# A change to a kernel

A Trainium2 kernel in Tile. Each change is traced through the code before it is run; then its result is given, and at the end why.

## The inputs

From the reference program:

~~~python
D_MODEL = 2048
BATCH = 1
SEQ = 512
DEPTH = 1
DEC_BATCH = 8
DEC_SEQ = 1
PAST_LEN = 2048
PAGE_SIZE = 128
N_META = 16
HG_WIDTH = D_MODEL // 2
AT_WIDTH = D_MODEL - HG_WIDTH
HG_DK = 128
HG_DV = 128
HG_HEADS = HG_WIDTH // HG_DV
HG_KW = HG_HEADS * HG_DK
AT_DQK = 64
AT_DV = 2 * AT_DQK
AT_HEADS = AT_WIDTH // AT_DV
AT_QKW = AT_HEADS * 2 * AT_DQK
N_BUCKETS = 32
MAX_DISTANCE = 128
MAX_EXACT = N_BUCKETS // 2
CHUNK = 64
Q_BLOCK = 128
RMS_EPS = 1e-6
NEG_INF = -1e30
PROJ_WIDTHS = [HG_KW, HG_KW, HG_WIDTH, HG_WIDTH, AT_QKW, AT_QKW, AT_WIDTH, AT_WIDTH]
D_IN = sum(PROJ_WIDTHS)
SPLIT_OFFSETS = [int(v) for v in np.cumsum(PROJ_WIDTHS)[:-1]]
kernel_name = "hymba_hgrn2_diffattn_decode_step"
_drawn_inputs = setup_inputs
def setup_inputs(seed: int = 0) -> dict:
    key = jax.random.key(seed)
    ks = jax.random.split(key, 16)
    n_pages = PAST_LEN // PAGE_SIZE
    n_phys = (5 * DEC_BATCH * n_pages + 3) // 4
    perm = jax.random.permutation(ks[5], n_phys)[:DEC_BATCH * n_pages]
    page_table = perm.reshape(DEC_BATCH, n_pages).astype(jnp.int32)
    f32 = jnp.float32
    return {
        "x_prompt": jax.random.normal(ks[0], (BATCH, SEQ, D_MODEL), f32),
        "x_sample": jax.random.normal(ks[1], (DEC_BATCH, DEC_SEQ, D_MODEL), f32),
        "cache_k": jax.random.normal(ks[2], (DEPTH, n_phys, PAGE_SIZE, AT_HEADS, 2 * AT_DQK), f32),
        "cache_v": jax.random.normal(ks[3], (DEPTH, n_phys, PAGE_SIZE, AT_HEADS, AT_DV), f32),
        "state_hgrn": 0.3 * jax.random.normal(ks[4], (DEPTH, DEC_BATCH, HG_HEADS, HG_DK, HG_DV), f32),
        "page_table": page_table,
        "meta_tokens": jax.random.normal(ks[6], (N_META, D_MODEL), f32),
        "rel_bias": 0.1 * jax.random.normal(ks[7], (N_BUCKETS, AT_HEADS), f32),
        "hgrn_lb": 0.1 * jax.random.normal(ks[8], (DEPTH + 1, HG_KW), f32),
        "norm_g": 1.0 + 0.02 * jax.random.normal(ks[9], (DEPTH, D_MODEL), f32),
        "w_in": jax.random.normal(ks[10], (DEPTH, D_MODEL, D_IN), f32) * D_MODEL ** -0.5,
        "hgrn_norm_g": 1.0 + 0.02 * jax.random.normal(ks[11], (DEPTH, HG_DV), f32),
        "diff_norm_g": 1.0 + 0.02 * jax.random.normal(ks[12], (DEPTH, AT_DV), f32),
        "diff_lambda": 0.1 * jax.random.normal(ks[13], (DEPTH, 4, AT_DQK), f32),
        "w_out": jax.random.normal(ks[14], (DEPTH, D_MODEL, D_MODEL), f32) * D_MODEL ** -0.5,
        "final_norm_g": 1.0 + 0.02 * jax.random.normal(ks[15], (D_MODEL,), f32),
    }
def setup_inputs(seed=0):
    import zlib
    import numpy as np
    out = dict(_drawn_inputs(seed))
    spreads = {}
    factors = {'rel_bias': 2.863,
     'hgrn_norm_g': 6.319,
     'diff_norm_g': 8.0,
     'diff_lambda': 8.0,
     'final_norm_g': 2.722}
    for name, (base, spread) in spreads.items():
        noise = np.random.default_rng([zlib.crc32(name.encode()), seed]).standard_normal(out[name].shape)
        drawn = base * np.exp(spread * noise) if base else spread * noise
        out[name] = __import__('jax').numpy.asarray(drawn.astype(out[name].dtype))
    for name, factor in factors.items():
        out[name] = (out[name] * factor).astype(out[name].dtype)
    return out
~~~

## The kernel

This version passes the check below. Parts that the changes do not touch are left out, as marked.

~~~python
import math
from contextlib import ExitStack
import numpy as np
import concourse.bass as bass
import concourse.tile as tile
from concourse import mybir
from concourse._compat import with_exitstack
F32 = mybir.dt.float32
F32R = mybir.dt.float32r
U32 = mybir.dt.uint32
I32 = mybir.dt.int32
AF = mybir.ActivationFunctionType
ALU = mybir.AluOpType
AX = mybir.AxisListType
P = 128
D = 2048
KC = D // P
# ... lines 18 to 27 stand in the diff
CHUNK = 64
EPS = 1e-6
NEG = -1e30
LAM_INIT = 0.8 - 0.6 * math.exp(-0.3 * 0)
W = 656
def rel_bucket(n):
    n = np.maximum(n, 0)
    nl = np.maximum(n, 16).astype(np.float32)
    large = 16 + (np.log(nl / np.float32(16)) / np.float32(math.log(128 / 16)) * np.float32(16)).astype(np.int32)
    return np.where(n < 16, n, np.minimum(large, 31))
def shape_constants():
# ... lines 39 to 49 stand in the diff
    far = np.full(P, rel_bucket(np.array(129)))
    near = rel_bucket(P - np.arange(P))
    new = np.zeros(P, np.int64)
# ... lines 53 to 60 stand in the diff
    def __init__(self, eng, clock, name):
        self.eng, self.clock, self.name = eng, clock, name
    def __getattr__(self, op):
        f = getattr(self.eng, op)
        def call(*a, **k):
            r = f(*a, **k)
            ap = a[0] if a else k["out"]
            if op == "tensor_reduce":
                ap = a[1]
            n = ap.free_size()
            if self.name == "pe":
# ... lines 72 to 77 stand in the diff
            return r
        return call
# ... lines 80 to 82 left out
def layer_kernel(ctx: ExitStack, tc: tile.TileContext, A):
    nc = tc.nc
    PSUM = bass.MemoryType.PSUM
    cp = ctx.enter_context(tc.tile_pool(name="const", bufs=1))
    big = ctx.enter_context(tc.tile_pool(name="big", bufs=1))
    wp = ctx.enter_context(tc.tile_pool(name="wp", bufs=2))
    mp = ctx.enter_context(tc.tile_pool(name="mp", bufs=1))
    sm = ctx.enter_context(tc.tile_pool(name="sm", bufs=2))
    psd = ctx.enter_context(tc.tile_pool(name="psd", bufs=3, space=PSUM))
    pst = ctx.enter_context(tc.tile_pool(name="pst", bufs=2, space=PSUM))
# ... lines 93 to 101 stand in the diff
        return pst.tile([P, 512], F32, name=name, tag="tp")
    def sc(name):
# ... lines 104 to 140 stand in the diff
    LEAD = 3
    def win(o):
# ... lines 143 to 149 stand in the diff
        blocks.append((f"ak{h}", win(AK + h), hk_))
    for h in range(H):
        blocks.append((f"av{h}", win(AV + h), hk_))
# ... lines 153 to 164 left out
    NB = len(blocks)
    raws, parts, psums = {}, {}, {}
    def load_raw(i):
        b, z = divmod(i, 2)
        if b < NB:
            raws[i] = wp.tile([P, KC // 2, P], F32, name="raw", tag="raw", bufs=3)
            load(out=raws[i], in_=blocks[b][1][z * D // 2:(z + 1) * D // 2, :].rearrange("(k p) n -> p k n", p=P))
    def split(u):
        if u >= NB * NG:
            return
        b, g = divmod(u, NG)
        i, z = divmod(u, NG // 2)
        raw = raws[i][:, z * GK:(z + 1) * GK, :]
        hi = wp.tile([P, GK, P], F32R, name="hi", tag="hi", bufs=4)
        lo = wp.tile([P, GK, P], F32R, name="lo", tag="lo", bufs=4)
        S.copy(hi, raw)
        (V if lo_on_dve(b, g) else G).tensor_tensor(lo, raw, hi.bitcast(F32), op=ALU.subtract)
        parts[u] = (hi, lo)
        if z == NG // 2 - 1:
# ... lines 184 to 239 stand in the diff
    lb = cp.tile([P, H], F32, name="lb")
    lb1 = cp.tile([P, H], F32, name="lb1")
    bm = cp.tile([P, 3, H], F32, name="bm")
    bdec = cp.tile([P, NPG, 2 * H], F32, name="bdec")
# ... lines 244 to 250 stand in the diff
        S.activation(dsum, dsum, AF.Exp)
        V.tensor_tensor(nlam, dsum[:, 1:2], dsum[:, 0:1], op=ALU.subtract)
# ... lines 253 to 259 stand in the diff
        V.tensor_tensor(lbm, lbe[:, 0, :], lbe[:, 1, :], op=ALU.add)
        V.reciprocal(lbm, lbm)
        V.tensor_tensor(lb, lbe[:, 0, :], lbm, op=ALU.mult)
        V.tensor_scalar(lb1, lb, -1.0, 1.0, op0=ALU.mult, op1=ALU.add)
        brow = hw.tile([H, W], F32, name="brow", tag="brow")
        for c0, c1 in ((0, 512), (512, W)):
# ... lines 266 to 268 left out
        load(out=rowd, in_=brow)
# ... lines 270 to 272 left out
        for i in range(3):
            T.matmul(t[:, i * H:(i + 1) * H], oh[:, OF + i * P:OF + (i + 1) * P], relb, start=True, stop=True)
        V.tensor_copy(bm.rearrange("p m h -> p (m h)"), t[:, :3 * H])
        for c in range(2):
# ... lines 277 to 282 stand in the diff
    mid = ctx.enter_context(ExitStack())
    hw = mid.enter_context(tc.tile_pool(name="hw", bufs=1))
    aq = mp.tile([P, H, CQ], F32, name="aq")
    ak = [None] * H
    hgm = [None] * H
    akS = cp.tile([P, NS, H], F32, name="akS")
    avS = cp.tile([P, NS, H], F32, name="avS")
# ... lines 290 to 298 left out
    slot = [0]
    flags = {}
# ... lines 301 to 303 left out
        flags[name] = slot[0]
    def spawn(gen, *after):
        threads.append([gen, list(after), 0])
# ... lines 307 to 318 left out
        return ran
    def fill():
# ... lines 321 to 338 stand in the diff
        while len(loaded) < min(upto, len(steps)):
            kind, s, g = steps[len(loaded)]
            if kind == "k" and g == 0:
                qbs[s] = pg.tile([P, H * P], F32, name="qb", tag="qb")
                load(out=qbs[s], in_=qd[s:s + 1, :].to_broadcast([P, H * P]))
            i = s * NPG + g
            t = pg.tile([P, H * P], F32, name="pgt", tag="pg", bufs=NPB)
# ... lines 346 to 365 stand in the diff
                spawn(softmax_dec(s), "snew")
        else:
# ... lines 368 to 379 stand in the diff
        load_pages(i + 1 + AHEAD)
        return True
# ... lines 382 to 384 left out
        V.tensor_tensor(scp, scp, bdec, op=ALU.add)
# ... lines 386 to 394 left out
        t2 = tp("t_mb")
# ... lines 396 to 402 left out
        t3 = tp("t_sum")
# ... lines 404 to 407 left out
        c1 = cf.rearrange("p (h c) -> p h c", c=2)[:, :, 1]
        V.tensor_scalar(c1, c1, nlam, None, op0=ALU.mult)
# ... lines 410 to 414 left out
        ws[s] = w
# ... lines 416 to 423 left out
    def decode_q():
        for b in range(2):
            qs = hw.tile([NS, 512], F32, name="qs", tag="t3", bufs=2)
# ... lines 427 to 433 stand in the diff
        yield
    def decode_snew():
# ... lines 436 to 446 left out
    def to_tok(src, h, name, tag, dst, dst_s):
        t = tp("t_" + name)
# ... lines 449 to 468 stand in the diff
            sq = hw.tile([P, 512], F32, name="sq", tag="t6")[:, :n]
        S.activation(sq, o, AF.Square)
# ... lines 471 to 474 left out
        S.activation(sq, sq, AF.Exp, scale=-0.5)
        yield
        fill()
        V.scalar_tensor_tensor(o, o, g, sq, op0=ALU.mult, op1=ALU.mult)
    avs = {}
    def attn_head(h):
        av = avs[h]
# ... lines 482 to 505 stand in the diff
    def attn():
        live = {}
        for n in range(4 * H + 3):
            h, j = divmod(n, 4)
            if n < 4 * H and j == 0:
                if f"head{h}" not in flags or flags[f"head{h}"] >= slot[0]:
                    yield f"head{h}"
                head = heads[h]
            i3, i2, i1 = live.get(n - 3), live.get(n - 2), live.get(n - 1)
# ... lines 515 to 523 stand in the diff
                    spawn(norm_chain(aq[:, a["h"], 0:SEQ], SEQ, gat, "ra"), f"attn{a['h']}")
                del live[n - 3]
            if i2:
                a, jj = i2["head"], i2["j"]
                L2 = (jj + 1) * P
                t = tp("t_w")
# ... lines 530 to 576 stand in the diff
        return hw.tile([P, CK], F32, name=n, tag=tag, bufs=bufs)
# ... lines 578 to 612 stand in the diff
        vkm = sm.tile([NM, 2, P], F32, name="vkm", bufs=1)
        S.copy(vkm.rearrange("p a d -> p (a d)"), t[:NM, P:3 * P])
        vtok = hw.tile([P, 4, P], F32, name="hvtok", tag="t5", bufs=2)
        S.copy(vtok.rearrange("p j d -> p (j d)"), vt)
        yield
        sd = pg.tile([P, NS, P], F32, name="sd", tag="pg", bufs=NPB)
        load(out=sd, in_=A["state_hgrn"][0, :, h].rearrange("s k v -> k s v"))
        vb = pg.tile([P, NS, P], F32, name="vb", tag="pg", bufs=NPB)
# ... lines 621 to 627 stand in the diff
        S.copy(ktok.rearrange("p j d -> p (j d)"), kt)
        st = sm.tile([P, P], F32, name="st", tag="st", bufs=5)
        S.copy(st, t[:, 0:P])
        yield f"hq{h}"
# ... lines 632 to 639 stand in the diff
                am, s0, s1, jj = prev
                op = psv.tile([P, 512], F32, name="ho", tag="pv")
                T.matmul(op[:, :P], vtok[:, jj, :], am, start=True, stop=False)
                q0 = jj * P
# ... lines 644 to 652 stand in the diff
            if prev:
                S.copy(o[:, jj * P:(jj + 1) * P], op[:, :P])
            prev = None
# ... lines 656 to 662 stand in the diff
                st = sm.tile([P, P], F32, name="st", tag="st", bufs=5)
                V.scalar_tensor_tensor(st, s1, eb[:, q0 + P - 1:q0 + P], u1[:, :P], op0=ALU.mult, op1=ALU.add)
                prev = (am, s0, s1, j)
            if j == 0:
# ... lines 667 to 676 stand in the diff
                S.copy(oSh[:, h, :], t[:, 0:NS])
            yield
        flag(f"hgrn{h}")
        yield from norm_chain(o[:, 0:SEQ], SEQ, ghg, "rh")
# ... lines 681 to 687 stand in the diff
        flag(name)
        if kind == "aq":
            evac(ps, aq[:, h, :], name)
            if h == H - 1:
                spawn(decode_q(), name)
# ... lines 693 to 699 stand in the diff
        elif kind == "av":
            avs[h] = hw.tile([P, CK], F32, name="av", tag="t0", bufs=1)
# ... lines 702 to 711 left out
        elif kind == "hi":
            hvs[h] = tl("hv", "t3", 2)
            evac(ps, hvs[h], name)
# ... lines 715 to 751 stand in the diff
        for o, g, gs, k0 in ((oSh.rearrange("p h s -> p (h s)"), ghg, gSh, 0), (oSa.rearrange("p s h -> p (s h)"), gat, gSa, H)):
            sq = sm.tile([P, NS * H], F32, name="sqs", bufs=1)
# ... lines 754 to 763 stand in the diff
    QW = D // NQ
# ... lines 765 to 809 left out
    def out_end(p):
# ... lines 811 to 833 left out
        else:
            V.tensor_scalar(xsm[0], xsm[0], r[:NS, 2:3], None, op0=ALU.mult)
            V.tensor_scalar(xsm[1][:, 0:QW], xsm[1][:, 0:QW], r[:NS, 2:3], None, op0=ALU.mult)
            V.scalar_tensor_tensor(xsm[1][:, QW:], xsm[1][:, QW:], r[:NS, 2:3], gl[:NS], op0=ALU.mult, op1=ALU.mult)
# ... lines 838 to 844 stand in the diff
            while any(f"hnorm{h}" not in flags for h in range(H)):
# ... lines 846 to 878 left out
    last = {}
    for ins in list(nc.cur_bb.bb.instructions):
        e = ins.engine
        if e in last:
            tc.add_manual_dep(ins, last[e].name, mybir.DependencyInfo(mybir.DependencyClass.NoSync, mybir.DependencyReason.DATA),
                              reason="order of issue")
        last[e] = ins
# ... lines 886 to 906 left out
~~~

## The check

Each version is built for the chip and then run in the instruction-level simulator with its race detector on. The run must end, and the outputs must be finite and agree with the reference within bounds. A version can fail by a data race, a semaphore race, a deadlock, NaN or inf, wrong values, a read of memory that it has not written, or a refusal by the build. The simulator fills memory that was never written with NaN and refuses most reads of bytes that still belong to an earlier tile. Tile gives a tile its slot at its first write; tiles of one tag take their slots in the order in which the code first writes them, while other ready work may be reordered; a deadlock over slots is found when the kernel is built.

## Change 1, to the kernel above

~~~diff
--- before.py
+++ after.py
@@ -18,10 +18,11 @@
 SEQ = 512
 NS = 8
 NM = 16
+CK = NM + SEQ + NS
+CQ = SEQ + NS
 S0 = SEQ
-M0 = SEQ + NS
-CQ = SEQ + NS
-CK = SEQ + NS + NM
+K0 = NM + SEQ
+NKEY = NM + SEQ
 H = 8
 NPG = 16
 NPHYS = 160
@@ -39,11 +40,11 @@
     ident = np.eye(P, dtype=np.float32)
     t = np.arange(P)
     pair = ((t[:, None] // CHUNK == t[None, :] // CHUNK) & (t[:, None] <= t[None, :])).astype(np.float32)
-    ones = np.ones((P, P), np.float32)
     scan = np.ones((P, CK), np.float32)
-    scan[:, 0:SEQ:CHUNK] = 0.0
-    scan[:, S0:M0 + 1] = 0.0
-    cst = np.concatenate([ident, pair, ones, scan], axis=1)
+    scan[:, 0] = 0.0
+    scan[:, NM:K0:CHUNK] = 0.0
+    scan[:, K0:] = 0.0
+    cst = np.concatenate([ident, pair, scan], axis=1)
     x = np.arange(W)
     dist = 400 - np.where(x < 528, x, x - W)
     strip = np.where(dist >= 0, rel_bucket(dist), 32)
@@ -53,8 +54,6 @@
     cols = np.concatenate([strip, far, near, new])
     oh = (np.arange(33)[:, None] == cols[None, :]).astype(np.float32)
     return cst, oh
-CI, CP_, CO, CS = 0, P, 2 * P, 3 * P
-NCST = 3 * P + CK
 OF = W
 NOH = W + 3 * P
 class Counted:
@@ -72,6 +71,8 @@
                 t = 0.11 if op == "transpose" else n * (1 if ap_dtype(a[1]) == F32R else 4) / 2400 + 0.004
             elif self.name == "dve":
                 t = 0.065 + n / 960 + (0.06 if op in ("scalar_tensor_tensor", "tensor_tensor_reduce") else 0)
+            elif self.name == "act":
+                t = 0.18 + n / 1400
             else:
                 t = 0.0
             self.clock[self.name] += t
@@ -93,9 +94,13 @@
     pss = ctx.enter_context(tc.tile_pool(name="pss", bufs=2, space=PSUM))
     psv = ctx.enter_context(tc.tile_pool(name="psv", bufs=1, space=PSUM))
     dr = ctx.enter_context(tc.tile_pool(name="dr", bufs=1, space=bass.MemoryType.DRAM))
-    clock = {"pe": 0.0, "dve": 0.0}
-    V, S, G, T = Counted(nc.vector, clock, "dve"), nc.scalar, nc.gpsimd, Counted(nc.tensor, clock, "pe")
+    clock = {"pe": 0.0, "dve": 0.0, "act": 0.0}
+    V, G, T = Counted(nc.vector, clock, "dve"), nc.gpsimd, Counted(nc.tensor, clock, "pe")
     load, store = nc.sync.dma_start, nc.scalar.dma_start
+    class Act(Counted):
+        def __getattr__(self, op):
+            return getattr(self.eng, op) if op == "preload_act_table_set" else Counted.__getattr__(self, op)
+    S = Act(nc.scalar, clock, "act")
     EXPLN = "natural_log_exp_and_others"
     S.preload_act_table_set(EXPLN)
     def tp(name):
@@ -104,37 +109,29 @@
         return pss.tile([P, 512], F32, name=name, tag="sc")
     pre = ctx.enter_context(ExitStack())
     hw = pre.enter_context(tc.tile_pool(name="pre", bufs=1))
-    cst = cp.tile([P, NCST], F32, name="cst")
-    x_src = [[(0, P, A["x_prompt"][0, j * P:(j + 1) * P, :])] for j in range(4)]
-    x_src.append([(0, NS, A["x_sample"][:, 0, :]), (NS, NM, A["meta_tokens"])])
-    xn = [P, P, P, P, NS + NM]
-    xs = []
-    for j in (4, 0, 1, 2, 3):
-        t = hw.tile([P, D], F32, name=f"x{j}", tag=f"L{j}")
-        xs.append(t)
-        for (r0, n, s_) in x_src[j]:
-            load(out=t[r0:r0 + n, :], in_=s_)
+    ident = cp.tile([P, P], F32, name="ident")
+    load(out=ident, in_=A["cst"][:, 0:P])
+    xn = [P, P, P, P, NM + NS]
+    xs = [None] * 5
+    def load_x(j):
+        xs[j] = hw.tile([P, D], F32, name=f"x{j}", tag=f"L{j % 4}")
         if j == 4:
-            load(out=cst, in_=A["cst"])
-    xs = xs[1:] + xs[:1]
-    ident = cst[:, CI:CI + P]
-    pairm = cst[:, CP_:CP_ + P].bitcast(U32)
-    ones = cst[:, CO:CO + P]
-    scanm = cst[:, CS:CS + CK]
-    rows = hw.tile([34, P], F32, name="rows", tag="rows")
-    store(out=rows[0:16, :], in_=A["norm_g"][0].rearrange("(k p) -> k p", p=P))
-    store(out=rows[16:32, :], in_=A["hgrn_lb"].rearrange("r (h p) -> (r h) p", p=P))
-    store(out=rows[32:33, :], in_=A["hgrn_norm_g"])
-    store(out=rows[33:34, :], in_=A["diff_norm_g"])
-    oh = hw.tile([33, NOH], F32, name="oh", tag="oh")
-    store(out=oh, in_=A["oh"])
-    relb = hw.tile([33, H], F32, name="relb", tag="relb")
-    V.memset(relb[32:33, :], NEG)
-    store(out=relb[0:32, :], in_=A["rel_bias"])
-    dl = hw.tile([P, 256], F32, name="dl", tag="dl")
-    store(out=dl, in_=A["diff_lambda"].rearrange("a b c -> a (b c)").to_broadcast([P, 256]))
-    ptab = cp.tile([1, P], I32, name="ptab")
-    store(out=ptab, in_=A["page_table"].rearrange("(o s) p -> o (s p)", o=1))
+            load(out=xs[j][0:NM, :], in_=A["meta_tokens"])
+            load(out=xs[j][NM:NM + NS, :], in_=A["x_sample"][:, 0, :])
+        else:
+            load(out=xs[j], in_=A["x_prompt"][0, j * P:(j + 1) * P, :])
+    gB = hw.tile([P, D], F32, name="gB", tag="gB")
+    store(out=gB, in_=A["norm_g"].to_broadcast([P, D]))
+    xs4 = hw.tile([NM + NS, D], F32, name="x4", tag="L3")
+    xs[4] = xs4
+    load(out=xs4[0:NM, :], in_=A["meta_tokens"])
+    load(out=xs4[NM:NM + NS, :], in_=A["x_sample"][:, 0, :])
+    load_x(0)
+    load_x(1)
+    ones = cp.tile([P, P], F32, name="ones")
+    G.memset(ones, 1.0)
+    eps = cp.tile([P, 1], F32, name="eps")
+    G.memset(eps, EPS)
     GK = 4
     NPB = 6
     NG = KC // GK
@@ -143,7 +140,8 @@
         return A["w_in"][0, :, o * P:(o + 1) * P]
     HQ, HF, HI, HG, AQ, AK, AV, AG = (8 * i for i in range(8))
     blocks = []
-    hq_, hk_ = ((0, CQ // 2), (CQ // 2, CQ)), ((0, CK // 2), (CK // 2, CK))
+    MID = NM + SEQ // 2
+    hq_, hk_ = ((NM, MID), (MID, CK)), ((0, MID), (MID, CK))
     for h in range(H):
         blocks.append((f"aq{h}", win(AQ + h), hq_))
     for h in range(H):
@@ -184,56 +182,93 @@
             load_raw(i + 3)
     def lo_on_dve(b, g):
         return b < 2 or (b < 8 and g % 2 == 0) or (b >= NIN + KC // 2 and g % 2 == 0)
-    def group(u, mh, ml):
+    def group(u, mh, ml, only=None):
         b, g = divmod(u, NG)
         halves = blocks[b][2]
-        if g == 0:
+        if b not in psums:
             psums[b] = [psd.tile([P, c1 - c0], F32, name="ps", tag="ps") for c0, c1 in halves]
-        hi, lo = parts.pop(u)
-        for (c0, c1), ps in zip(halves, psums[b]):
+        hi, lo = parts[u] if only == 0 else parts.pop(u)
+        for z, ((c0, c1), ps) in enumerate(zip(halves, psums[b])):
+            if only not in (None, z):
+                continue
             for kk in range(GK):
                 k = g * GK + kk
-                T.matmul(ps, hi[:, kk, :], mh[k][:, c0:c1], start=k == 0, stop=False)
-                T.matmul(ps, hi[:, kk, :], ml[k][:, c0:c1], start=False, stop=False)
+                T.matmul(ps, hi[:, kk, :], mh[g][:, kk, c0:c1], start=k == 0, stop=False)
+                T.matmul(ps, hi[:, kk, :], ml[g][:, kk, c0:c1], start=False, stop=False)
             for kk in range(GK):
                 k = g * GK + kk
-                T.matmul(ps, lo[:, kk, :], mh[k][:, c0:c1], start=False, stop=k == KC - 1)
-    for i in range(3):
-        load_raw(i)
-    t = tp("t_rows")
-    T.transpose(t[:, :34], rows, ident[:34, :34])
-    cols = cp.tile([P, 34], F32, name="cols")
-    V.tensor_copy(cols, t[:, :34])
-    gx = cols[:, 0:16]
-    ghg, gat = cols[:, 32:33], cp.tile([P, 1], F32, name="gat")
-    V.tensor_scalar(gat, cols[:, 33:34], 1.0 - LAM_INIT, None, op0=ALU.mult)
-    eps = cp.tile([P, 1], F32, name="eps")
-    V.memset(eps, EPS)
-    junk = hw.tile([P, D], mybir.dt.bfloat16, name="junk", tag="junk")
-    xh = [big.tile([P, CK], F32R, name=f"xh{k}", tag=f"xh{k}") for k in range(KC)]
-    xl = [big.tile([P, CK], F32R, name=f"xl{k}", tag=f"xl{k}") for k in range(KC)]
-    for j in (4, 0, 1, 2, 3):
+                T.matmul(ps, lo[:, kk, :], mh[g][:, kk, c0:c1], start=False, stop=k == KC - 1)
+    load_raw(0)
+    xh = [big.tile([P, GK, CK], F32R, name=f"xh{g}", tag=f"xh{g}") for g in range(NG)]
+    xl = [big.tile([P, GK, CK], F32R, name=f"xl{g}", tag=f"xl{g}") for g in range(NG)]
+    junk = mp.tile([P, D], mybir.dt.bfloat16, name="junk", tag="aq")
+    turn = [0]
+    def normalise(j):
         n = xn[j]
         ss = sm.tile([P, 1], F32, name="ss", bufs=4)
         S.activation(junk[:n], xs[j][:n], AF.Square, accum_out=ss[:n])
         S.activation(ss[:n], ss[:n], AF.Ln, scale=1.0 / D, bias=eps[:n])
         S.activation(ss[:n], ss[:n], AF.Exp, scale=-0.5)
-        V.tensor_scalar(xs[j][:n], xs[j][:n], ss[:n], None, op0=ALU.mult)
+        for c0 in range(0, D, 512):
+            c1 = c0 + 512
+            V.scalar_tensor_tensor(xs[j][:n, c0:c1], xs[j][:n, c0:c1], ss[:n], gB[:n, c0:c1], op0=ALU.mult, op1=ALU.mult)
+    def to_columns(j, g):
+        turn[0] += 1
+        t = (tp if turn[0] % 2 else sc)("t_x")
+        for kk in range(GK):
+            T.transpose(t[:, kk * P:(kk + 1) * P], xs[j][:, (g * GK + kk) * P:(g * GK + kk + 1) * P], ident)
+        t3 = t.rearrange("p (k c) -> p k c", c=P)
+        cs = slice(NM + j * P, NM + (j + 1) * P)
+        S.copy(xh[g][:, :, cs], t3)
+        V.tensor_tensor(xl[g][:, :, cs], t3, xh[g][:, :, cs].bitcast(F32), op=ALU.subtract)
+    normalise(4)
     t = sc("t_xs")
     for k in range(KC):
-        T.transpose(t[:, k * 24:k * 24 + 24], xs[4][:24, k * P:(k + 1) * P], ident[:24, :24])
-    for u in range(LEAD):
+        T.transpose(t[:, k * 24:k * 24 + 24], xs4[:, k * P:(k + 1) * P], ident[:24, :24])
+    x24 = hw.tile([P, KC, 24], F32, name="x24", tag="x24")
+    V.tensor_copy(x24.rearrange("p k c -> p (k c)"), t[:, :KC * 24])
+    load_x(2)
+    load_x(3)
+    load_raw(1)
+    load_raw(2)
+    for u in range(2):
         split(u)
-    for k in range(KC):
-        ks = slice(k * P, (k + 1) * P)
-        t4 = tp("t_x")
-        for j in range(4):
-            T.transpose(t4[:, j * P:(j + 1) * P], xs[j][:, ks], ident)
-        S.activation(xh[k][:, :SEQ], t4, AF.Copy, scale=gx[:, k:k + 1])
-        V.scalar_tensor_tensor(xl[k][:, :SEQ], t4, gx[:, k:k + 1], xh[k][:, :SEQ].bitcast(F32), op0=ALU.mult, op1=ALU.subtract)
-        tk = t[:, k * 24:k * 24 + 24]
-        S.activation(xh[k][:, SEQ:CK], tk, AF.Copy, scale=gx[:, k:k + 1])
-        V.scalar_tensor_tensor(xl[k][:, SEQ:CK], tk, gx[:, k:k + 1], xh[k][:, SEQ:CK].bitcast(F32), op0=ALU.mult, op1=ALU.subtract)
+    for g in range(NG):
+        for c0, c1, s0, s1 in ((0, NM, 0, NM), (K0, CK, NM, NM + NS)):
+            xv = x24[:, g * GK:(g + 1) * GK, s0:s1]
+            G.tensor_copy(xh[g][:, :, c0:c1], xv)
+            G.tensor_tensor(xl[g][:, :, c0:c1], xv, xh[g][:, :, c0:c1].bitcast(F32), op=ALU.subtract)
+    normalise(0)
+    normalise(1)
+    for j in range(2):
+        for g in range(NG):
+            to_columns(j, g)
+    normalise(2)
+    split(2)
+    normalise(3)
+    split(3)
+    for g in range(NG):
+        group(g, xh, xl, 0)
+        to_columns(2, g)
+    for g in range(NG):
+        to_columns(3, g)
+    rows = hw.tile([18, P], F32, name="rows", tag="rows")
+    store(out=rows[0:16, :], in_=A["hgrn_lb"].rearrange("r (h p) -> (r h) p", p=P))
+    store(out=rows[16:17, :], in_=A["hgrn_norm_g"])
+    store(out=rows[17:18, :], in_=A["diff_norm_g"])
+    oh = hw.tile([33, NOH], F32, name="oh", tag="oh")
+    store(out=oh, in_=A["oh"])
+    relb = hw.tile([33, H], F32, name="relb", tag="relb")
+    V.memset(relb[32:33, :], NEG)
+    store(out=relb[0:32, :], in_=A["rel_bias"])
+    dl = hw.tile([P, 256], F32, name="dl", tag="dl")
+    store(out=dl, in_=A["diff_lambda"].rearrange("a b c -> a (b c)").to_broadcast([P, 256]))
+    ptab = cp.tile([1, P], I32, name="ptab")
+    store(out=ptab, in_=A["page_table"].rearrange("(o s) p -> o (s p)", o=1))
+    cst = cp.tile([P, P + CK], F32, name="cst")
+    store(out=cst, in_=A["cst"][:, P:])
+    pairm = cst[:, 0:P].bitcast(U32)
+    scanm = cst[:, P:P + CK]
     dp = hw.tile([P, 2, 64], F32, name="dp", tag="dp")
     dlv = dl.rearrange("p (a b c) -> p a b c", a=2, b=2)
     nlam = cp.tile([P, 1], F32, name="nlam")
@@ -244,7 +279,14 @@
     b_far, b_near, b_new = bm[:, 0, :], bm[:, 1, :], bm[:, 2, :]
     rowd = dr.tile([H, W], F32, name="rowd")
     skew = dr.tile([H, P * W], F32, name="skew")
+    gat = cp.tile([P, 1], F32, name="gat")
+    cols = cp.tile([P, 18], F32, name="cols")
+    ghg = cols[:, 16:17]
     def small_constants():
+        t = tp("t_rows")
+        T.transpose(t[:, :18], rows, ident[:18, :18])
+        V.tensor_copy(cols, t[:, :18])
+        V.tensor_scalar(gat, cols[:, 17:18], 1.0 - LAM_INIT, None, op0=ALU.mult)
         V.tensor_tensor(dp, dlv[:, :, 0, :], dlv[:, :, 1, :], op=ALU.mult)
         dsum = sm.tile([P, 2], F32, name="dsum", bufs=1)
         V.tensor_reduce(dsum, dp, axis=AX.X, op=ALU.add)
@@ -253,7 +295,7 @@
         V.tensor_scalar(nlam, nlam, -LAM_INIT, None, op0=ALU.add)
         lbm = sm.tile([P, H], F32, name="lbm", bufs=1)
         lbe = sm.tile([P, 2, H], F32, name="lbe", bufs=1)
-        lbr = cols[:, 16:32].rearrange("p (r h) -> p r h", r=2)
+        lbr = cols[:, 0:16].rearrange("p (r h) -> p r h", r=2)
         V.tensor_tensor(lbm, lbr[:, 0, :], lbr[:, 1, :], op=ALU.max)
         V.tensor_tensor(lbe, lbr, lbm.unsqueeze(1).to_broadcast([P, 2, H]), op=ALU.subtract)
         S.activation(lbe, lbe, AF.Exp)
@@ -277,6 +319,9 @@
             bv = bdec.rearrange("p g (h c) -> p g h c", c=2)[:, :, :, c]
             V.tensor_copy(bv[:, 0:NPG - 1, :], b_far.unsqueeze(1).to_broadcast([P, NPG - 1, H]))
             V.tensor_copy(bv[:, NPG - 1, :], b_near)
+    for g in range(NG):
+        group(g, xh, xl, 1)
+        split(NG + g)
     small_constants()
     pre.close()
     pg = ctx.enter_context(tc.tile_pool(name="pg", bufs=1))
@@ -321,18 +366,26 @@
         while clock["dve"] < clock["pe"] and page_step():
             pass
         clock["dve"] = max(clock["dve"], clock["pe"])
+        clock["act"] = max(clock["act"], clock["pe"] - 2.0)
+    def later(slots, **k):
+        def gen():
+            yield slots
+            store(**k)
+        spawn(gen())
     qd = dr.tile([NS, H * P], F32, name="qd")
     hvd = [dr.tile([NS, P], F32, name=f"hvd{h}") for h in range(H)]
     ck = A["cache_k"][0].rearrange("g t h d -> g t (h d)")
     cv = A["cache_v"][0].rearrange("g t h d -> g t (h d)")
     scs, qbs, ws, accs = {}, {}, {}, {}
     AHEAD = NPB - 1
-    plan = [("k", 0), ("k", 1)]
+    ACT_SLACK = 0.0
+    steps = [("k", s, g) for s in range(2) for g in range(NPG)]
     for s in range(NS):
-        plan.append(("v", s))
-        if s + 2 < NS:
-            plan.append(("k", s + 2))
-    steps = [(kind, s, g) for kind, s in plan for g in range(NPG)]
+        ks = [("k", s + 2, g) for g in range(NPG)] if s + 2 < NS else []
+        vs = [("v", s, g) for g in range(NPG)]
+        steps += ks[:2]
+        for i in range(NPG):
+            steps += vs[i:i + 1] + ks[i + 2:i + 3]
     loaded = []
     done = [0]
     def load_pages(upto):
@@ -346,20 +399,33 @@
             r = nc.sync.value_load(ptab[0:1, i:i + 1], min_val=0, max_val=NPHYS - 1)
             load(out=t, in_=(ck if kind == "k" else cv)[bass.ds(r, 1), :, :].rearrange("o t c -> (o t) c"))
             loaded.append(t)
+    scaled = set()
+    def scale_page(i):
+        kind, s, g = steps[i]
+        vt = loaded[i].rearrange("p (h d) -> p h d", d=P)
+        for h in range(H):
+            S.activation(vt[:, h, :], vt[:, h, :], AF.Copy, scale=ws[s][:, g, h:h + 1])
+        scaled.add(i)
+    def prepare(i):
+        while i < len(steps) and steps[i][0] == "k":
+            i += 1
+        if i < len(loaded) and i not in scaled and f"w{steps[i][1]}" in flags and clock["act"] < clock["pe"] + ACT_SLACK:
+            scale_page(i)
     def page_step():
         i = done[0]
         if i >= len(steps):
             return False
         kind, s, g = steps[i]
-        if kind == "k" and flags.get("q", slot[0]) >= slot[0]:
+        if kind == "k" and (flags.get("q", slot[0]) >= slot[0] or g == 0 and s > 1 and f"w{s - 2}" not in flags):
             return False
-        if kind == "v" and f"w{s}" not in flags:
+        if kind == "v" and (f"w{s}" not in flags or g == 0 and s and flags.get(f"pv{s - 1}", slot[0]) >= slot[0]):
             return False
         load_pages(i + 1)
         pt = loaded[i]
         if kind == "k":
             if g == 0:
                 scs[s] = sm.tile([P, NPG + 1, 2 * H], F32, name="scd", bufs=2)
+            prepare(i + 1)
             V.tensor_tensor(pt, pt, qbs[s], op=ALU.mult)
             V.tensor_reduce(scs[s][:, g, :], pt.rearrange("p (a d) -> p a d", d=64), axis=AX.X, op=ALU.add)
             if g == NPG - 1:
@@ -368,12 +434,18 @@
             if g == 0:
                 accs[s] = pg.tile([P, H, P], F32, name="acc", tag="acc")
             acc, w = accs[s], ws[s]
+            prepare(i + 1)
             vt = pt.rearrange("p (h d) -> p h d", d=P)
-            for h in range(H):
-                if g == 0:
-                    V.tensor_scalar(acc[:, h, :], vt[:, h, :], w[:, g, h:h + 1], None, op0=ALU.mult)
-                else:
-                    V.scalar_tensor_tensor(acc[:, h, :], vt[:, h, :], w[:, g, h:h + 1], acc[:, h, :], op0=ALU.mult, op1=ALU.add)
+            if g and i in scaled:
+                V.tensor_tensor(acc, acc, vt, op=ALU.add)
+            elif i in scaled:
+                V.tensor_copy(acc, vt)
+            else:
+                for h in range(H):
+                    if g == 0:
+                        V.tensor_scalar(acc[:, h, :], vt[:, h, :], w[:, g, h:h + 1], None, op0=ALU.mult)
+                    else:
+                        V.scalar_tensor_tensor(acc[:, h, :], vt[:, h, :], w[:, g, h:h + 1], acc[:, h, :], op0=ALU.mult, op1=ALU.add)
             if g == NPG - 1:
                 spawn(pv_end(s))
         done[0] += 1
@@ -427,7 +499,7 @@
             t = tp("t_q")
             for h in range(4):
                 T.transpose(t[:NS, h * P:(h + 1) * P], aq[:, b * 4 + h, S0:S0 + NS], ident)
-            V.tensor_scalar(qs, t[:NS, :], -1.0, None, op0=ALU.mult)
+            S.activation(qs, t[:NS, :], AF.Copy, scale=-1.0)
             store(out=qd[:, b * 512:(b + 1) * 512], in_=qs)
         load_pages(AHEAD)
         flag("q")
@@ -449,20 +521,16 @@
         for j in range(4):
             T.transpose(t[:, j * P:(j + 1) * P], src[:, j * P:(j + 1) * P], ident)
         t2 = tp("t2_" + name)
-        T.transpose(t2[:NS + NM, 0:P], src[:, S0:CK], ident)
-        T.transpose(t2[:NM, P:2 * P], src[:, M0:CK], ident)
-        tok = hw.tile([P, 4, P], F32, name=name, tag=tag, bufs=2)
-        S.copy(tok.rearrange("p j d -> p (j d)"), t)
-        st = sm.tile([NS + NM, P], F32, name="stk", bufs=1)
-        S.copy(st, t2[:NS + NM, 0:P])
-        vm = sm.tile([NM, P], F32, name="vm", bufs=2)
-        S.copy(vm, t2[:NM, P:2 * P])
-        store(out=dst[0, 0, NM:, h, :].rearrange("(j p) d -> p j d", p=P), in_=tok)
-        store(out=dst[0, 0, 0:NM, h, :], in_=st[NS:NS + NM])
-        store(out=dst_s[0, :, 0, h, :], in_=st[0:NS])
-        return tok, vm
+        T.transpose(t2[:NM + NS, 0:P], src[:, SEQ:CK], ident)
+        tok = hw.tile([P, 5, P], F32, name=name, tag=tag, bufs=2)
+        S.copy(tok[:, 0:4, :].rearrange("p j d -> p (j d)"), t)
+        S.copy(tok[:NM + NS, 4, :], t2[:NM + NS, 0:P])
+        store(out=dst[0, 0, 0:SEQ, h, :].rearrange("(j p) d -> p j d", p=P), in_=tok[:, 0:4, :])
+        store(out=dst[0, 0, SEQ:NKEY, h, :], in_=tok[0:NM, 4, :])
+        store(out=dst_s[0, :, 0, h, :], in_=tok[NM:NM + NS, 4, :])
+        return tok
     def k_out(h):
-        to_tok(ak[h], h, "ktok", "t4", A["k_prompt"], A["k_sample"])
+        to_tok(ak[h], h, "ktok", "t5", A["k_prompt"], A["k_sample"])
         yield
     def norm_chain(o, n, g, name, sq=None):
         if sq is None:
@@ -482,24 +550,10 @@
         strip = hw.tile([P, 528], F32, name="strip", tag="t1", bufs=2)
         flat = skew[h]
         load(out=strip, in_=bass.AP(tensor=flat.tensor, offset=flat.offset, ap=[[W - 1, P], [1, 528]]))
-        vtok, vm = to_tok(av, h, "vtok", "t5", A["v_prompt"], A["v_sample"])
-        V.tensor_copy(avS[:, :, h], av[:, S0:S0 + NS])
-        yield
-        pms = []
-        for c in range(2):
-            cs = slice(c * 64, (c + 1) * 64)
-            pm = sc("pm")
-            for i in range(4):
-                T.matmul(pm[:, (3 - i) * NM:(4 - i) * NM], aq[cs, h, i * P:(i + 1) * P], ak[h][cs, M0:CK], start=True, stop=True)
-            pms.append(pm)
-        smt = sm.tile([P, 2, 4, NM], F32, name="smt")
-        for c in range(2):
-            V.tensor_tensor(smt[:, c], pms[c][:, :4 * NM].rearrange("p (j m) -> p j m", j=4),
-                            strip[:, 0:512].rearrange("p (j x) -> p j x", x=P)[:, :, 0:NM], op=ALU.add)
-        mm = sm.tile([P, 2, 4], F32, name="mm")
-        V.tensor_reduce(mm, smt, axis=AX.X, op=ALU.min)
-        heads[h] = dict(h=h, strip=strip, vtok=vtok, vm=vm, smt=smt, mm=mm, nm=sm.tile([P, 2, 4], F32, name="nm"),
-                        s1=sm.tile([P, 2, 4], F32, name="s1"), s2=sm.tile([P, 2, 4], F32, name="s2"))
+        vtok = to_tok(av, h, "vtok", "t5", A["v_prompt"], A["v_sample"])
+        G.tensor_copy(avS[:, :, h], av[:, K0:CK])
+        heads[h] = dict(h=h, strip=strip, vtok=vtok, nm=sm.tile([P, 3, 4], F32, name="nm"),
+                        s1=sm.tile([P, 4, 2], F32, name="s1"))
         flag(f"head{h}")
         yield
     heads = {}
@@ -515,9 +569,9 @@
             if i3:
                 a, jj = i3["head"], i3["j"]
                 o = i3["o"]
-                T.matmul(o[:, :P], a["vm"], i3["wmT"], start=True, stop=False)
                 for i in range(jj + 1):
-                    T.matmul(o[:, :P], a["vtok"][:, i, :], i3["wT"][:, i * P:(i + 1) * P], start=False, stop=i == jj)
+                    T.matmul(o[:, :P], a["vtok"][:, i, :], i3["wT"][:, i * P:(i + 1) * P], start=i == 0, stop=False)
+                T.matmul(o[:, :P], a["vtok"][0:NM, jj + 1, :], i3["wmT"], start=False, stop=True)
                 S.copy(aq[:, a["h"], jj * P:(jj + 1) * P], o[:, :P])
                 if jj == 3:
                     flag(f"attn{a['h']}")
@@ -530,47 +584,51 @@
                 for i in range(jj + 1):
                     T.transpose(t[:, i * P:(i + 1) * P], i2["p"][0][:, i * P:(i + 1) * P], ident)
                 i2["o"] = psv.tile([P, 512], F32, name="o", tag="pv")
-                T.transpose(i2["o"][:NM, P:2 * P], i2["wm"], ident)
+                T.transpose(i2["o"][:NM, P:2 * P], i2["p"][0][:, L2:L2 + NM], ident)
                 i2["wT"] = hw.tile([P, 512], F32, name="wT", tag="t4", bufs=2)
                 S.copy(i2["wT"][:, :L2], t[:, :L2])
                 i2["wmT"] = sm.tile([NM, P], F32, name="wmT")
                 S.copy(i2["wmT"], i2["o"][:NM, P:2 * P])
             if n < 4 * H:
-                L = (j + 1) * P
-                it = dict(head=head, j=j, p=[], sc=[])
+                L = (j + 1) * P + NM
+                it = dict(head=head, j=j, p=[], sc=[], se=[])
                 live[n] = it
                 for c in range(2):
                     cs = slice(c * 64, (c + 1) * 64)
                     s_ = sc("sc")
-                    T.matmul(s_[:, :L], aq[cs, h, j * P:(j + 1) * P], ak[h][cs, 0:L], start=True, stop=True)
+                    T.matmul(s_[:, :min(L, 512)], aq[cs, h, j * P:(j + 1) * P], ak[h][cs, 0:min(L, 512)], start=True, stop=True)
                     it["sc"].append(s_)
+                    if L > 512:
+                        e_ = tp("se")
+                        T.matmul(e_[:, :NM], aq[cs, h, j * P:(j + 1) * P], ak[h][cs, 512:L], start=True, stop=True)
+                        it["se"].append(e_)
             fill()
             if i1:
                 a, jj = i1["head"], i1["j"]
-                L1 = (jj + 1) * P
+                L1 = (jj + 1) * P + NM
+                p0, p1 = i1["p"]
                 r = sm.tile([P, 2], F32, name="r")
-                V.tensor_tensor(r, a["s1"][:, :, jj], a["s2"][:, :, jj], op=ALU.add)
-                V.reciprocal(r, r)
+                V.reciprocal(r, a["s1"][:, jj, :])
                 V.tensor_scalar(r[:, 1:2], r[:, 1:2], nlam, None, op0=ALU.mult)
-                p0, p1 = i1["p"]
-                V.tensor_scalar(p1[:, :L1], p1[:, :L1], r[:, 1:2], None, op0=ALU.mult)
-                V.scalar_tensor_tensor(p0[:, :L1], p0[:, :L1], r[:, 0:1], p1[:, :L1], op0=ALU.mult, op1=ALU.add)
-                pm_ = a["smt"][:, :, 3 - jj, :]
-                wm = i1["wm"] = sm.tile([P, NM], F32, name="wm")
-                V.tensor_scalar(wm, pm_[:, 1, :], r[:, 1:2], None, op0=ALU.mult)
-                V.scalar_tensor_tensor(wm, pm_[:, 0, :], r[:, 0:1], wm, op0=ALU.mult, op1=ALU.add)
+                S.activation(p1[:, :L1], p1[:, :L1], AF.Copy, scale=r[:, 1:2])
             if n < 4 * H:
                 a = head
+                x0 = 384 - j * P
                 for c in range(2):
-                    p = hw.tile([P, 512], F32, name=f"p{c}", tag=f"t{2 + c}", bufs=2)
+                    p = hw.tile([P, NKEY], F32, name=f"p{c}", tag=f"t{2 + c}", bufs=2)
                     it["p"].append(p)
-                    V.tensor_tensor_reduce(p[:, :L], it["sc"][c][:, :L], a["strip"][:, 400 - j * P:528], 1.0, a["mm"][:, c, 3 - j:4 - j],
+                    m = 3.0e38
+                    if L > 512:
+                        m = a["nm"][:, 2, c:c + 1]
+                        V.tensor_tensor_reduce(p[:, 512:L], it["se"][c][:, :NM], a["strip"][:, x0 + 512:x0 + L], 1.0, 3.0e38,
+                                               op0=ALU.add, op1=ALU.min, accum_out=m)
+                    V.tensor_tensor_reduce(p[:, :min(L, 512)], it["sc"][c][:, :min(L, 512)], a["strip"][:, x0:x0 + min(L, 512)], 1.0, m,
                                            op0=ALU.add, op1=ALU.min, accum_out=a["nm"][:, c, j:j + 1])
                 for c in range(2):
                     p, nm = it["p"][c], a["nm"][:, c, j:j + 1]
-                    S.activation(p[:, :L], p[:, :L], AF.Exp, bias=nm, scale=-1.0, accum_out=a["s1"][:, c, j:j + 1])
-                    pm_ = a["smt"][:, c, 3 - j, :]
-                    S.activation(pm_, pm_, AF.Exp, bias=nm, scale=-1.0, accum_out=a["s2"][:, c, j:j + 1])
+                    S.activation(p[:, :L], p[:, :L], AF.Exp, bias=nm, scale=-1.0, accum_out=a["s1"][:, j, c:c + 1])
+            if i1:
+                V.scalar_tensor_tensor(p0[:, :L1], p0[:, :L1], r[:, 0:1], p1[:, :L1], op0=ALU.mult, op1=ALU.add)
             yield
     fts, hvs, qes, ebs = {}, {}, {}, {}
     def tl(n, tag, bufs):
@@ -578,35 +636,33 @@
     def hgrn(h):
         f = fts[h]
         kx, b = tl("hk", "t1", 2), tl("hb", "t1", 2)
-        V.tensor_scalar(f, f, lb1[:, h:h + 1], lb[:, h:h + 1], op0=ALU.mult, op1=ALU.add)
-        V.tensor_scalar(kx, f, -1.0, 1.0, op0=ALU.mult, op1=ALU.add)
+        S.activation(f, f, AF.Identity, scale=lb1[:, h:h + 1], bias=lb[:, h:h + 1])
+        S.activation(kx, f, AF.Identity, scale=-1.0, bias=1.0)
         S.activation(f, f, AF.Ln)
         yield f"hgrn{h - 1}" if h else None
         V.tensor_tensor_scan(b, scanm, f, 0.0, op0=ALU.mult, op1=ALU.add)
         ke, kd, eb = f, tl("kd", "t2", 2), tl("eb", "t2", 2)
         ebs[h] = eb
         S.activation(eb, b, AF.Exp)
-        S.activation(ke, b, AF.Exp, scale=-1.0)
-        bl = b[:, CHUNK - 1:SEQ:CHUNK]
-        V.tensor_tensor(kd[:, :SEQ].rearrange("p (c t) -> p c t", t=CHUNK), bl.unsqueeze(2).to_broadcast([P, 8, CHUNK]),
-                        b[:, :SEQ].rearrange("p (c t) -> p c t", t=CHUNK), op=ALU.subtract)
-        V.tensor_tensor(kd[:, M0:CK], b[:, CK - 1:CK].to_broadcast([P, NM]), b[:, M0:CK], op=ALU.subtract)
-        yield
-        S.activation(kd[:, :SEQ], kd[:, :SEQ], AF.Exp)
-        S.activation(kd[:, M0:CK], kd[:, M0:CK], AF.Exp)
-        V.tensor_tensor(ke[:, :SEQ], ke[:, :SEQ], kx[:, :SEQ], op=ALU.mult)
-        yield
-        V.tensor_tensor(kd[:, :SEQ], kd[:, :SEQ], kx[:, :SEQ], op=ALU.mult)
-        V.tensor_tensor(kd[:, M0:CK], kd[:, M0:CK], kx[:, M0:CK], op=ALU.mult)
+        S.activation(ke[:, 0:K0], b[:, 0:K0], AF.Exp, scale=-1.0)
+        bl = b[:, NM + CHUNK - 1:K0:CHUNK]
+        G.tensor_tensor(kd[:, NM:K0].rearrange("p (c t) -> p c t", t=CHUNK), bl.unsqueeze(2).to_broadcast([P, 8, CHUNK]),
+                        b[:, NM:K0].rearrange("p (c t) -> p c t", t=CHUNK), op=ALU.subtract)
+        G.tensor_tensor(kd[:, 0:NM], b[:, NM - 1:NM].to_broadcast([P, NM]), b[:, 0:NM], op=ALU.subtract)
+        yield
+        S.activation(kd[:, 0:K0], kd[:, 0:K0], AF.Exp)
+        G.tensor_tensor(ke[:, NM:K0], ke[:, NM:K0], kx[:, NM:K0], op=ALU.mult)
+        yield
+        G.tensor_tensor(kd[:, 0:K0], kd[:, 0:K0], kx[:, 0:K0], op=ALU.mult)
         yield f"hi{h}"
         v = hvs[h]
         t = sc("t_hv")
-        T.transpose(t[:NS, 0:P], v[:, S0:S0 + NS], ident)
-        T.transpose(t[:NM, P:2 * P], v[:, M0:CK], ident)
-        T.transpose(t[:NM, 2 * P:3 * P], kd[:, M0:CK], ident)
+        T.transpose(t[:NS, 0:P], v[:, K0:CK], ident)
+        T.transpose(t[:NM, P:2 * P], v[:, 0:NM], ident)
+        T.transpose(t[:NM, 2 * P:3 * P], kd[:, 0:NM], ident)
         vt = tp("t_hvt")
         for j in range(4):
-            T.transpose(vt[:, j * P:(j + 1) * P], v[:, j * P:(j + 1) * P], ident)
+            T.transpose(vt[:, j * P:(j + 1) * P], v[:, NM + j * P:NM + (j + 1) * P], ident)
         hv8 = sm.tile([NS, P], F32, name="hv8", bufs=1)
         S.copy(hv8, t[:NS, 0:P])
         store(out=hvd[h], in_=hv8)
@@ -621,7 +677,7 @@
         load(out=vb, in_=hvd[h].rearrange("(o s) d -> o s d", o=1).to_broadcast([P, NS, P]))
         kt = tp("t_hkt")
         for j in range(4):
-            T.transpose(kt[:, j * P:(j + 1) * P], kd[:, j * P:(j + 1) * P], ident)
+            T.transpose(kt[:, j * P:(j + 1) * P], kd[:, NM + j * P:NM + (j + 1) * P], ident)
         t = sc("t_s0")
         T.matmul(t[:, 0:P], vkm[:, 1, :], vkm[:, 0, :], start=True, stop=True)
         ktok = hw.tile([P, 4, P], F32, name="hktok", tag="t4", bufs=2)
@@ -632,8 +688,8 @@
         qe = qes[h]
         o = mp.tile([P, CQ], F32, name="hgm", tag=f"ak{h}")
         hgm[h] = o
-        eS = eb[:, S0:S0 + NS].unsqueeze(2).to_broadcast([P, NS, P])
-        kS = kx[:, S0:S0 + NS].unsqueeze(2).to_broadcast([P, NS, P])
+        eS = eb[:, K0:CK].unsqueeze(2).to_broadcast([P, NS, P])
+        kS = kx[:, K0:CK].unsqueeze(2).to_broadcast([P, NS, P])
         prev = None
         for j in range(5):
             if prev:
@@ -644,9 +700,9 @@
                 T.matmul(op[:, 0:CHUNK], s0, qe[:, q0:q0 + CHUNK], start=False, stop=False)
                 T.matmul(op[:, CHUNK:P], s1, qe[:, q0 + CHUNK:q0 + P], start=False, stop=True)
             if j < 4:
-                cs = slice(j * P, (j + 1) * P)
+                ks, cs = slice(NM + j * P, NM + (j + 1) * P), slice(j * P, (j + 1) * P)
                 ap, u0, u1 = sc("at"), sc("up"), tp("up")
-                T.matmul(ap[:, :P], ke[:, cs], qe[:, cs], start=True, stop=True)
+                T.matmul(ap[:, :P], ke[:, ks], qe[:, cs], start=True, stop=True)
                 T.matmul(u0[:, :P], ktok[0:CHUNK, j, :], vtok[0:CHUNK, j, :], start=True, stop=True)
                 T.matmul(u1[:, :P], ktok[CHUNK:P, j, :], vtok[CHUNK:P, j, :], start=True, stop=True)
             fill()
@@ -656,7 +712,7 @@
             if j < 4:
                 am = amask[j % 2]
                 V.copy_predicated(am, pairm, ap[:, :P])
-                q0 = j * P
+                q0 = NM + j * P
                 s0 = st
                 s1 = sm.tile([P, P], F32, name="st", tag="st", bufs=5)
                 V.scalar_tensor_tensor(s1, s0, eb[:, q0 + CHUNK - 1:q0 + CHUNK], u0[:, :P], op0=ALU.mult, op1=ALU.add)
@@ -667,10 +723,10 @@
                 G.tensor_tensor(vb, vb, kS, op=ALU.mult)
                 G.tensor_tensor(sd, sd, eS, op=ALU.mult)
             if j == 2:
-                V.tensor_tensor(sd, sd, vb, op=ALU.add)
+                G.tensor_tensor(sd, sd, vb, op=ALU.add)
             if j == 4:
-                store(out=A["s_prompt"][0, 0, h], in_=st)
-                store(out=A["s_sample"][0, :, h].rearrange("s k v -> k s v"), in_=sd)
+                later(2, out=A["s_prompt"][0, 0, h], in_=st)
+                later(2, out=A["s_sample"][0, :, h].rearrange("s k v -> k s v"), in_=sd)
                 t = tp("t_os")
                 for s in range(NS):
                     T.matmul(t[:, s:s + 1], sd[:, s, :], qe[:, S0 + s:S0 + s + 1], start=True, stop=True)
@@ -681,7 +737,8 @@
         flag(f"hnorm{h}")
     def evac(ps, dst, name):
         for (c0, c1), p in zip(blocks[bidx[name]][2], ps):
-            S.activation(dst[:, c0:c1], p, AF.Copy, scale=-0.125 if name[:2] == "aq" else 1.0)
+            o_ = 0 if dst.free_size() == CK else NM
+            S.activation(dst[:, c0 - o_:c1 - o_], p, AF.Copy, scale=-0.125 if name[:2] == "aq" else 1.0)
     bidx = {b[0]: i for i, b in enumerate(blocks)}
     def block_done(name, ps):
         kind, h = name[:2], int(name[2:]) if name[0] != "o" else 0
@@ -693,7 +750,7 @@
         elif kind == "ak":
             ak[h] = mp.tile([P, CK], F32, name=f"ak{h}", tag=f"ak{h}")
             evac(ps, ak[h], name)
-            V.tensor_copy(akS[:, :, h], ak[h][:, S0:S0 + NS])
+            G.tensor_copy(akS[:, :, h], ak[h][:, K0:CK])
             spawn(k_out(h), name)
             if h == H - 1:
                 spawn(decode_snew(), name)
@@ -715,37 +772,39 @@
         elif kind == "hq":
             qe = qes[h] = hw.tile([P, CQ], F32, name="qe", tag="t3", bufs=2)
             eb = ebs[h]
-            half = CQ // 2
-            V.tensor_tensor(qe[:, 0:half], ps[0], eb[:, 0:half], op=ALU.mult)
-            V.tensor_tensor(qe[:, half:SEQ], ps[1][:, 0:SEQ - half], eb[:, half:SEQ], op=ALU.mult)
-            V.tensor_copy(qe[:, S0:CQ], ps[1][:, SEQ - half:half])
+            half = SEQ // 2
+            V.tensor_tensor(qe[:, 0:half], ps[0], eb[:, NM:MID], op=ALU.mult)
+            V.tensor_tensor(qe[:, half:SEQ], ps[1][:, 0:half], eb[:, MID:K0], op=ALU.mult)
+            V.tensor_copy(qe[:, S0:CQ], ps[1][:, half:half + NS])
         elif kind in ("hg", "ag"):
             g = hw.tile([P, CQ], F32, name="gate", tag="t3", bufs=2)
             for (c0, c1), p in zip(hq_, ps):
-                S.activation(g[:, c0:c1], p, AF.Silu)
+                S.activation(g[:, c0 - NM:c1 - NM], p, AF.Silu)
             mix, gs = (hgm[h], gSh) if kind == "hg" else (aq[:, h, :], gSa)
             if name == blocks[NIN - 1][0]:
-                for _ in gate(g, mix, gs[:, h, :]):
+                for _ in gate(g, mix, gs[:, h, :], True):
                     pass
                 flag("gates")
             else:
                 spawn(gate(g, mix, gs[:, h, :]), name)
         else:
             out_block(int(name[1]), int(name[2:]), ps[0])
-    def gate(g, mix, gs):
-        fill()
-        V.tensor_tensor(mix[:, 0:SEQ], mix[:, 0:SEQ], g[:, 0:SEQ], op=ALU.mult)
-        V.tensor_copy(gs, g[:, S0:CQ])
-        yield
-    mh, ml = [None] * KC, [None] * KC
+    def gate(g, mix, gs, last=False):
+        e = V if last else G
+        e.tensor_tensor(mix[:, 0:SEQ], mix[:, 0:SEQ], g[:, 0:SEQ], op=ALU.mult)
+        e.tensor_copy(gs, g[:, S0:CQ])
+        yield
+    mh, ml = [None] * NG, [None] * NG
     def mixed(k):
         return hgm[k] if k < H else aq[:, k - H, :]
     def mix_split(k, c0, c1):
-        if mh[k] is None:
-            mh[k] = big.tile([P, CQ], F32R, name=f"mh{k}", tag=f"xh{k}")
-            ml[k] = big.tile([P, CQ], F32R, name=f"ml{k}", tag=f"xl{k}")
-        S.copy(mh[k][:, c0:c1], mixed(k)[:, c0:c1])
-        V.tensor_tensor(ml[k][:, c0:c1], mixed(k)[:, c0:c1], mh[k][:, c0:c1].bitcast(F32), op=ALU.subtract)
+        g, kk = divmod(k, GK)
+        if mh[g] is None:
+            mh[g] = big.tile([P, GK, CQ], F32R, name=f"mh{g}", tag=f"xh{g}")
+            ml[g] = big.tile([P, GK, CQ], F32R, name=f"ml{g}", tag=f"xl{g}")
+        hi, lo = mh[g][:, kk, c0:c1], ml[g][:, kk, c0:c1]
+        S.copy(hi, mixed(k)[:, c0:c1])
+        V.tensor_tensor(lo, mixed(k)[:, c0:c1], hi.bitcast(F32), op=ALU.subtract)
     def decode_end():
         V.tensor_tensor(wnew, wnew, avS, op=ALU.mult)
         V.tensor_tensor(oSa, oSa, wnew, op=ALU.add)
@@ -754,10 +813,11 @@
             yield from norm_chain(o, NS * H, g, "rs", sq)
             ov = oSh if k0 == 0 else oSa.rearrange("p s h -> p h s")
             V.tensor_tensor(gs, gs, ov, op=ALU.mult)
-            for h in range(H):
-                k = k0 + h
-                V.tensor_copy(mh[k][:, S0:CQ], gs[:, h, :])
-                V.tensor_tensor(ml[k][:, S0:CQ], gs[:, h, :], mh[k][:, S0:CQ].bitcast(F32), op=ALU.subtract)
+            for g in range(2):
+                gg = k0 // GK + g
+                gv = gs[:, g * GK:(g + 1) * GK, :]
+                V.tensor_copy(mh[gg][:, :, S0:CQ], gv)
+                V.tensor_tensor(ml[gg][:, :, S0:CQ], gv, mh[gg][:, :, S0:CQ].bitcast(F32), op=ALU.subtract)
             yield
         flag("samp")
     NQ = 4
@@ -838,7 +898,8 @@
             for i in range(2):
                 store(out=A["y_sample"][:, 0, i * 1024:(i + 1) * 1024], in_=xsm[i])
     todo = []
-    for u in range(NB * NG):
+    block_done(blocks[0][0], psums.pop(0))
+    for u in range(NG, NB * NG):
         slot[0] += 1
         b, g = divmod(u, NG)
         if b == NIN and g == 0:
~~~

### Trace

1. Hunks in order.
 - Columns become meta 0:16, prompt 16:528, sample 528:536 (`CK`=536, `K0`=528, `NKEY`=528). `cst` loses `ones`, and `scan` is re-cut.
 - `Counted` and `Act` keep a clock for ScalarE.
 - The prologue brings tiles `gB`, `x4` and `x3` on `L3`, `x24`, `junk` on mp tag `aq`, and per-group `xh`/`xl`. Block 0 is computed in two halves through `group(..., only)`.
 - Small constants load later.
 - The decode step order is interleaved, and `scale_page` works on ScalarE.
 - `to_tok` makes a [P,5,P] tile on `t5`. Attention folds meta into the key row and adds `se` on `tp`.
 - hgrn moves ops to G and S. `later` delays two stores.
 - `gate`, `mix_split` and `decode_end` are regrouped, and the loop starts at u=4.

2. Prologue tiles. Does `x3` overwrite `x4` on `L3` too early? `load_x(3)` stands after the sixteen `T.transpose(... xs4[:, k * P:(k + 1) * P] ...)`. Those are the last reads, so the slot passes after them. `x24` is written whole: 16×24=384 columns out of one `sc` bank. The fills then use s=0:16 for meta and 16:24 for sample, matching the two loads of `x4`. `junk` is 4096 B inside the `aq` slot of 8·520·4=16640 B, and its last use precedes the first `aq` write. `eps` and `ident` are written before `normalise(4)`.

3. Coverage of `xh[g]`. G writes 0:16 and 528:536. `to_columns(j, g)` writes 16+128j to 144+128j, so j=0 covers 16:144 and j=3 covers 400:528; all 536 are written. Does the early `group(g, xh, xl, 0)` read ahead of its data? It takes columns NM:MID = 16:272, which are j=0 and j=1 only, and both are issued before. The second half, 272:536, follows `to_columns(3, g)`. G reads only SBUF here, as the Trainium skill requires, since GpSimd has no PSUM access.

4. Splits. `hi`/`lo` have four buffers. Units 0..3 are split before the halves, and `only == 0` keeps `parts[u]`. The second pass pops unit g and then splits 4+g, which takes the slot just read: g=0 gives unit 4, g=3 gives unit 7. `raw` has three buffers. `split(1)` asks for raw 3 in the slot of raw 0, whose two readers are already issued. The hidden loop body may split unit u+`LEAD`=7 again at u=4. If so, it rewrites the same values from `raws[3]`, and its slot comes from the first copy of unit 7, which no matmul reads. No cycle is visible. The hidden lines decide whether it happens at all.

5. PSUM of block 0. `psd` has three slots. Halves 256 and 264 take two, each under 512 fp32 columns. Key blocks use 272 and 264. `block_done(blocks[0][0], psums.pop(0))` evacuates them before block 1 needs its second slot. `evac` subtracts NM when the destination is 520 wide: 16:272 goes to 0:256 and 272:536 to 256:520. For 536 the offset is 0.

6. Key and value output. `t2[:24]` comes from columns 512:536, being 16 last prompt keys and 8 samples. Rows 0:512 come from chunks 0..3, rows 512:528 from `tok[0:NM, 4]`, and samples from `tok[16:24, 4]`. Only written rows of chunk 4 are read. Attention also reads `vtok[0:NM, jj+1]`: for jj=3 that is `tok[0:16, 4]`, written.

7. Attention indices. For j=0, L=144 and strip 384:528. For j=3, L=528, x0=0, scores 0:512 in `sc`, and 512:528 in `se` with strip 512:528. The old code used 400−128j+k for prompt key k and 384−128j+m for meta; the new base 384−128j over meta-first columns gives both. `nm[:, 2, c]` is written just before it seeds the second reduction at j=3; otherwise the seed is 3.0e38 with `min`. Do two `se` tiles exhaust `tp`? `t_w` is copied by ScalarE ahead in its queue, so the second `se` waits on that copy alone, and `fill` between them and their readers takes no `tp`. `p` has two buffers: `p[n]` needs `p[n-2]`, whose transposes are issued earlier in the iteration, and `p1[n-2]` was read last in the iteration before.

8. hgrn. `scan` is zero at 0, 16, 80, ..., 464 and in 528:536. `bl` takes 79, 143, ..., 527: eight chunk ends. `kd` is written for 0:528 and never read beyond. `ke` is exponentiated over 0:528, and its later reads stay in 16:528. Sample readers use `eb` and `kx` at 528:536, both written whole. `qe` multiplies 256 columns by `eb[16:272]`, 256 by `eb[272:528]`, and copies 8. State decay uses q0=16+128j: j=0 reads 79 and 143, j=3 reads 463 and 527. `Identity` with AP scale and bias is the affine the skill gives ScalarE.

9. Decode order. Could the interleaving starve a slot? `scd` has two buffers, and k(s) at s>1 waits for flag `w{s-2}`. `qb` for the next sample waits on the last product of the previous one, whose pages were loaded earlier on the same queue. `acc` has one buffer, and v(s) at g=0 waits for `pv{s-1}`; the setter is in left-out lines. `w` for s+2 can be made while v(s) g=14,15 are outstanding, since k15 precedes them; the buffer count and place of `w` are left out, so that stays open. `prepare` touches only a page below `len(loaded)` with its `w` flag set, and a scaled page is added once, unscaled pages going through the multiply path. ScalarE scaling and the VectorE add share a tile, so the framework orders them.

10. `later(2, ...)` yields an integer. The thread runner is left out, though its entry carries a third field 0. `sd` stays in tag `pg` for a few more slots. With `sd` and possibly the next head's `sd` and `vb` held, three of six slots still remain for pages, and `prepare` looks only one or two pages on, so ScalarE does not block ahead of that store on a page needing it.

11. Output side. `mh[g]` is [P,4,520] in the slot of `xh[g]` with 536 columns. `mix_split` writes prompt columns per kk. `decode_end` writes `[:, :, 512:520]` from `gs[:, 4g:4g+4, :]`, shape [P,4,8] on both sides. The inner `g` shadows the norm vector only after its use. `gate` on G touches SBUF alone.

12. Weighing. No printed line gives a certain fault. The riskiest new access is the early half of block 0; the line `halves[0] = (NM, MID)` with j=0,1 already turned closes it. Open risks are the buffers of `w`, the integer yield and the repeated split, all in hidden lines; the first would show as a deadlock. The forecast is a pass.

Verdict before the run: it passes the check (chance of passing: 66 in 100).

### Result

The version deadlocked.

~~~text
DeadlockException: Deadlock detected!
Tile p1_6198 (needed by I-6199, InstCustomDveAnt from kernel.py::65) is waiting for a slot of tag 't3' of pool 'hw' (bufs=2); all of that tag's slots are held by hv_6138, p1_6104.
Tile raw_6207 (needed by I-6208, InstDMACopy from kernel.py::169) is waiting for a slot of tag 'raw' (without tag= or offset=, a tile's tag is its name) of pool 'wp' (bufs=3); all of that tag's slots are held by raw_5600, raw_5795, raw_6007.
If the tiles on a line above must be live at the same time, raise bufs= for their tag or give some of them another tag.
  line 964, in kernel: with tile.TileContext(nc) as tc:
~~~

## Trying a fix

Tag `t3` of pool `hw` has two slots, held by `hv_6138` and `p1_6104`, when `p1_6198` must be written. In `attn`, slot n writes its `p` tiles in the `tensor_tensor_reduce` loop. Change 1 moved the `scalar_tensor_tensor` that last reads `p1` of slot n-1 below that loop, so VectorE's issue order puts the release of `p1_6104` after the write of `p1_6198`. Two `p1` tiles fill the tag alone. `hv`, evacuated between them, makes three; its transposes in `hgrn` stand behind further yields, likely behind the stuck slot. `raw_6207` in `wp` (bufs=3) is likely stalled behind this. One repair is to end the old `p1` before the new one is written. Moving the read up does so without another buffer in `hw`, whose remaining space is not printed; the scale stays on ScalarE.

~~~diff
--- before.py
+++ after.py
@@ -612,4 +612,5 @@
                 V.tensor_scalar(r[:, 1:2], r[:, 1:2], nlam, None, op0=ALU.mult)
                 S.activation(p1[:, :L1], p1[:, :L1], AF.Copy, scale=r[:, 1:2])
+                V.scalar_tensor_tensor(p0[:, :L1], p0[:, :L1], r[:, 0:1], p1[:, :L1], op0=ALU.mult, op1=ALU.add)
             if n < 4 * H:
                 a = head
@@ -628,6 +629,4 @@
                     p, nm = it["p"][c], a["nm"][:, c, j:j + 1]
                     S.activation(p[:, :L], p[:, :L], AF.Exp, bias=nm, scale=-1.0, accum_out=a["s1"][:, j, c:c + 1])
-            if i1:
-                V.scalar_tensor_tensor(p0[:, :L1], p0[:, :L1], r[:, 0:1], p1[:, :L1], op0=ALU.mult, op1=ALU.add)
             yield
     fts, hvs, qes, ebs = {}, {}, {}, {}
~~~

The last read of the old `p1` now precedes the new `p1` write on VectorE, so `hv` and one `p1` fit the two slots. The moved instruction waits for the ScalarE scale, which waits for `r`, issued earlier on VectorE; this closes no cycle and takes no space. `p0` keeps its life up to the transposes two slots on. Left-out buffer counts, the integer yield of `later` and the decode order may still hide a second fault, so a pass is only somewhat likelier than not. Chance of passing: 68 in 100.

The patched version passed the check.

The run confirms that ending the old `p1` before the new one is written clears the deadlock, and the check found no second fault; the patched version was not run on a chip. The patch cures the fault for the check. It gives up the overlap of the ScalarE scale with VectorE's reductions. A third buffer for `t3` might keep it, but that was not tried: the space in `hw` is not printed, and `qe` and `gate` also take slots of that tag. The order behind `hv` and `raw` remains a guess at left-out lines.

## Why change 1 failed

The deciding rule is this: a tile takes its slot at its first write, and the slot is freed only after the tile's last access. Before change 1 the combine of `p0` and `p1` stood ahead of the reductions that write the new `p1`, so one slot sufficed beside `hv`.

On a chip. The build stops while the instructions are being ordered, so no program exists and nothing reaches a chip.

The trace in hindsight. Step 7 went wrong. It says "`p` has two buffers: `p[n]` needs `p[n-2]`" and so assumed that both `t3` slots belong to `p1`. Its remark that `p1[n-2]` is read last one iteration earlier held before change 1 too. It missed that this read now stands after the first write of `p1[n-1]` in that iteration, and it did not list the other users of `t3`. They are printed: `tl("hv", "t3", 2)`, `qs`, `qe` and `gate`.

Step 12 ranked the early half of block 0 as riskiest and quoted `halves[0] = (NM, MID)`, a line that is not in the code; the printed one is `hq_, hk_ = ((NM, MID), (MID, CK)), ((0, MID), (MID, CK))`. It also placed the possible deadlock at the buffers of `w`, which the message does not name. Its "Open risks are the buffers of `w`, the integer yield and the repeated split, all in hidden lines" leaves out the moved `scalar_tensor_tensor`, which is printed and which the patch shows to be decisive.

Step 10's "`prepare` looks only one or two pages on" is too narrow: `prepare` skips key steps, so from the last value page of one sample it can reach the first value page of the next, three steps on. The message does not tie this to the deadlock, and the patched version passed with it unchanged.

To carry over. When a change moves a tile's last read past the first write of the next tile of its tag, count the tiles of that tag live at that write, including those of other names and threads that share the tag, against `bufs`.
